# A change to a kernel

A Trainium2 kernel in raw Bass. Each change is traced through the code before it is run; then its result is given, and at the end why.

## The inputs

From the reference program:

~~~python
D_MODEL = 1024
BATCH = 1
SEQ = 1024
DEPTH = 1
PLE_DIM = 256
ATTN_HEADS = 8
ATTN_KV_HEADS = 2
ATTN_HEAD_DIM = 64
ATTN_GROUPS = ATTN_HEADS // ATTN_KV_HEADS
WINDOW = 128
ATTN_BLOCK = 128
ROPE_THETA = 10000.0
DN_HEADS = 4
DN_HEAD_DIM = 128
DN_CONV = 4
DN_CHUNK = 64
D_FF = 4 * D_MODEL
EPS = 1e-6
ATTN_Q = ATTN_HEADS * ATTN_HEAD_DIM
ATTN_KV = ATTN_KV_HEADS * ATTN_HEAD_DIM
DN_W = DN_HEADS * DN_HEAD_DIM
MIX_WIDTH = ATTN_Q + DN_W
SPLIT_SIZES = (ATTN_Q, ATTN_KV, ATTN_KV, DN_W, DN_W, DN_W, DN_W, DN_HEADS, DN_HEADS)
D_IN = sum(SPLIT_SIZES)
CONV_CH = 3 * DN_W
D_MIX = D_MODEL
POOL_WINDOWS = (2, 4, 8, 16)
POOL_GROUPS = len(POOL_WINDOWS)
POOL_CH = 64
POOL_WIDTH = POOL_GROUPS * POOL_CH
MAX_WIN = max(POOL_WINDOWS)
HGRN_WIDTH = D_MIX - POOL_WIDTH
HGRN_HEAD_DIM = 128
HGRN_HEADS = HGRN_WIDTH // HGRN_HEAD_DIM
CHUNK = 64
D_FF_2 = 4 * D_MODEL
RMS_EPS = 1e-5
IN_WIDTH = POOL_WIDTH + 4 * HGRN_WIDTH
_drawn_inputs = setup_inputs
def setup_inputs(seed=0):
    out = dict(first_inputs(seed))
    for name, value in second_inputs(seed + 1).items():
        if name != "x":
            out[name + "_2"] = value
    return out
def setup_inputs(seed=0):
    import zlib
    import numpy as np
    out = dict(_drawn_inputs(seed))
    spreads = {}
    factors = {'norm_mix': 3.431,
     'dn_norm': 5.731,
     'sinks': 64.0,
     'norm_mlp': 8.507,
     'norm_ple': 200.0,
     'p': 6.068,
     'w_ple_gate': 8.0,
     'w_ple_proj': 6.09}
    for name, (base, spread) in spreads.items():
        noise = np.random.default_rng([zlib.crc32(name.encode()), seed]).standard_normal(out[name].shape)
        drawn = base * np.exp(spread * noise) if base else spread * noise
        out[name] = __import__('jax').numpy.asarray(drawn.astype(out[name].dtype))
    for name, factor in factors.items():
        out[name] = (out[name] * factor).astype(out[name].dtype)
    return out
~~~

## The kernel

This version passes the check below. Parts that the changes do not touch are left out, as marked.

~~~python
from contextlib import ExitStack
import numpy as np
import concourse.bass as bass
from concourse import mybir
F32 = mybir.dt.float32
F32R = mybir.dt.float32r
I32 = mybir.dt.int32
ACT = mybir.ActivationFunctionType
ALU = mybir.AluOpType
AX_X = mybir.AxisListType.X
P = 128
SEQ = 1024
D = 1024
KT = D // P
HALF = 512
HD = 64
# ... lines 17 to 23 left out
NPAIR = FF // (2 * P)
DCH = 4
U_ORDER, D_ORDER = (1, 7, 5, 6, 2, 3, 4), (1, 2, 6, 5, 3, 7, 4)
U_STEPS, D_STEPS = 7 * (NPAIR - 1), 28 * DCH
STEPS = U_STEPS + D_STEPS
# ... lines 29 to 34 left out
UNITS_OUT = KT + 1
# ... lines 36 to 44 left out
U_MLP2 = U_WO2 + UNITS_OUT
# ... lines 46 to 48 left out
USES_OUT = 2 * KT - 1
# ... lines 50 to 55 left out
V_MLP2 = V_WO2 + USES_OUT
SM = 32
C_IDENT, C_ONES, C_TRI, C_DECAY, C_SMALL = 0, P, 2 * P, 3 * P, 4 * P
C_ROWS = C_SMALL + 6 * SM
C_POOLT = C_ROWS + 3 + 64
C_POOLW = C_POOLT + 2 * 16
C_EPS = C_POOLW + 2
CONSTS = C_EPS + 6
(G_MIX, G_MLP, G_PLE, G_FIN, G_MIX2, G_MLP2, G_FIN2) = range(0, 7 * KT, KT)
# ... lines 65 to 69 left out
P_SCALE = P_SINK + QH
P_HGN = P_SCALE + 2
PARAMS = P_HGN + HG_H
POOL_STEPS = (10, 24)
E_1, E_128, E_2, E_ONE, E_ZERO = range(5)
def constants():
# ... lines 76 to 106 left out
    half = HD // 2
# ... lines 108 to 113 left out
def build(nc, w_stream, w_up, w_down, x_t, p_t, params, pool_w, consts, att_masks, rope_cos, rope_sin, h_spill, h_ops,
          out_t):
    ctx = ExitStack()
    with ctx:
# ... lines 118 to 126 left out
        res = place("res", [P, KT, SEQ])
        x_at = at[0]
        x_hi = place("x_hi", [P, KT, SEQ], F32R)
        out_sq = place("out_sq", [P, KT, SEQ], F32, x_at)
# ... lines 131 to 139 left out
        r_tok = place("r_tok", [P, SEQ])
        tmp = place("tmp", [P, 2, SEQ])
        cst = place("cst", [P, CONSTS])
        par = place("par", [P, PARAMS])
# ... lines 144 to 155 left out
        mid = ctx.enter_context(nc.psum_tensor("mid", [P, 4, HALF], F32))
# ... lines 157 to 166 left out
        LEFT, RIGHT = slice(0, HALF), slice(HALF, SEQ)
# ... lines 168 to 188 left out
        def added(b, c, q, m):
            return (b * DCH + c) * 40 + 4 * sum(DOWN_ADDS[:q]) + (m + 1) * DOWN_ADDS[q]
# ... lines 191 to 217 left out
        def step_index(c, q, m):
            return U_STEPS + 28 * c + 4 * q + m
# ... lines 220 to 230 left out
        QUARTER = SEQ // 4
        norm_sums, norm_log, norm_rows = mid[:, 1, 0:QUARTER], tmp[:, 1, 0:QUARTER], mid[:, :, 0:QUARTER]
# ... lines 233 to 239 left out
        def factors(n):
            return n + 1 if n < 3 else n - 1
# ... lines 242 to 255 left out
        ones = cst[:, C_ONES:C_ONES + P]
# ... lines 257 to 270 left out
        def later(ap, w, j):
            first = (0, 3 * w, 5 * w)[j]
# ... lines 273 to 292 left out
        def from_banks(first_bank, banks, first, n, rows=slice(0, P)):
# ... lines 294 to 310 left out
        sq_done = sem("sq_done")
        acc_done = sem("acc_done")
        norm_psum = sem("norm_psum")
        ln_done = sem("ln_done")
        r_ready = sem("r_ready")
# ... lines 316 to 351 left out
        def _(sp):
            sp.dma_start(state[:, 0:2, :].rearrange("p a b -> p (a b)"), w_stream[0][:, 0:KT * SM]).then_inc(w_loaded[0], 16)
            sp.dma_start(par[:, :], params).then_inc(params_in, 16)
            for j in range(KT):
                sp.dma_start(res[:, j, :], x_t[:, j, :]).then_inc(x_in[j], 16)
# ... lines 357 to 360 left out
                elif j == 3:
                    sp.dma_start(cst[:, :], consts).then_inc(consts_in, 16)
# ... lines 363 to 370 left out
            def mlp(b, u0, prefetch):
# ... lines 372 to 376 left out
                def load_h(o):
# ... lines 378 to 380 left out
                    if o < 2:
                        sp.wait_ge(s["step_done"], b * STEPS + LAST_PAIR + 1)
                    else:
                        sp.wait_ge(s["h_lo"], (b * 7 * DCH + o - 1) * 4)
# ... lines 385 to 409 left out
                for i in range(1, NPAIR):
                    g = b * STEPS + 7 * (i - 1)
                    if i < NPAIR - 1:
                        sp.wait_ge(s["part_lo"], g + 4)
# ... lines 414 to 416 left out
                        sp.wait_ge(s["part_lo"], g + 5)
                        load_up(i + 1, A12)
                        if i == 1:
                            store_h22(0)
                            store_h11(0)
                            sp.wait_ge(s["part_lo"], g + 7)
# ... lines 423 to 425 left out
                    else:
                        load_h(0)
                        store_rest(i - 1, (2, 7))
                        sp.wait_ge(s["step_done"], g + 3)
# ... lines 430 to 434 left out
                    if 1 < i < NPAIR - 1:
                        sp.wait_ge(s["part_lo"], g + 7)
# ... lines 437 to 439 left out
                sp.wait_ge(s["step_done"], b * STEPS + LAST_PAIR + 6)
# ... lines 441 to 445 left out
                sp.wait_ge(s["part_lo"], b * STEPS + U_STEPS)
                for k, unit in enumerate(prefetch):
                    sp.dma_start(w_raw[:, unit % 2, :], w_stream[unit]).then_inc(w_loaded[unit % 2], 16)
                for c in range(DCH):
                    more = c < DCH - 1
                    def parts_used(q):
                        sp.wait_ge(s["part_lo"], b * STEPS + step_index(c, q, 3) + 1)
# ... lines 453 to 455 left out
                    if more:
                        sp.wait_ge(s["down_sum"], (b * DCH + c + 1) * 16)
# ... lines 458 to 467 left out
                        parts_used(6)
                        load_down(c + 1, A22)
                        load_h(7 * c + 9)
            units(4, U_PROJ)
            mlp(0, U_MLP1, (U_PROJ, U_PROJ + 1))
            units(U_PROJ + 2, UNITS - 1)
# ... lines 474 to 483 stand in the diff
            def split(slot, loaded, started, n):
                pool.wait_ge(w_loaded[slot], loaded)
                pool.wait_ge(unit_started, started)
                nc.gpsimd.tensor_tensor(idle[:, 0:1], idle[:, 1:2], idle[:, 1:2], ALU.add)
                for part in PIECES:
                    ins = nc.gpsimd.tensor_scalar(w_hi[:, slot, part], w_raw[:, slot, part], 1.0, None, ALU.mult)
# ... lines 490 to 496 left out
            def units(first, last):
                with pool.Fori(first // 2, last // 2) as i:
# ... lines 499 to 507 left out
            def mlp(b, u0):
                for g in range(STEPS):
                    if b == 0 and g == PROJ_SPLIT:
                        proj_lo()
                    pool.wait_ge(s["part_hi"], b * STEPS + g + 1)
                    low, high, raw = half_slot(w_lo, u0, g), half_slot(w_hi, u0, g), weight_source(u0, g)
                    for n in range(HALF // P):
                        part = slice(n * P, (n + 1) * P)
                        ins = nc.gpsimd.tensor_tensor(low[:, part], raw[:, part], high[:, part], ALU.subtract)
                    ins.then_inc(s["part_lo"], 1)
            units(2, U_PROJ)
            mlp(0, U_MLP1)
# ... lines 520 to 528 left out
        def _(pe):
            def mm(out, w, x, start, stop):
                return nc.tensor.matmul(out, w, x, start=start, stop=stop)
# ... lines 532 to 594 left out
            def sum_rows(out2, src, sem_out):
                for b in range(2):
                    ins = mm(out2[:, b * HALF:(b + 1) * HALF], ones, src[:, b * HALF:(b + 1) * HALF], True, True)
                ins.then_inc(sem_out, 1)
            def quarter_sums(bank, src, sem_out, first=0):
                for q in range(4):
                    ins = mm(mid[32 * q:32 * q + 32, bank, first:first + QUARTER], ones[:, 0:32],
                             src[:, q * QUARTER:(q + 1) * QUARTER], True, True)
                ins.then_inc(sem_out, 1)
            def quarter_rows(first, src, sem_out):
                for q in range(4):
                    ins = mm(mid[:, q, first:first + QUARTER], ones[32 * q:32 * q + 1, :], src[32 * q:32 * q + 1, 0:QUARTER],
                             True, True)
                ins.then_inc(sem_out, 1)
            def square_sum(n, j, sq):
                pe.wait_ge(sq_done, n * KT + j + 1)
                for q in range(4):
                    ins = mm(norm_sums[32 * q:32 * q + 32, :], ones[:, 0:32], sq[:, q * QUARTER:(q + 1) * QUARTER],
                             j == 0, j == KT - 1)
                ins.then_inc(acc_done, 1)
            def log_rows(n):
                pe.wait_ge(ln_done, factors(n))
                for q in range(4):
                    ins = mm(norm_rows[:, q, :], ones[32 * q:32 * q + 1, :], norm_log[32 * q:32 * q + 1, :], True, True)
                ins.then_inc(norm_psum, 1)
# ... lines 620 to 624 left out
            def high_first(unit, use, t, x_count, full=pair_full):
                if t < KT:
                    pe.wait_ge(hi_done, x_count + t)
                    part_of_product(unit, use, unit % 2, use % 2, [t], KT, 0, P, X_HI, X_LO, passes=(0, 2), full=full, final=1)
                if t >= X_LAG:
                    pe.wait_ge(x_ready, x_count + t - X_LAG)
                    part_of_product(unit, use, unit % 2, use % 2, [t - X_LAG], KT, 0, P, X_HI, X_LO, passes=(1,), full=full,
                                    final=1)
            def proj_with_norm(unit, use, n, squares, x_count, full=pair_full):
                for t in range(KT + X_LAG):
                    high_first(unit, use, t, x_count, full)
                    if t in (1, 4):
                        for j in range(0 if t == 1 else 4, 4 if t == 1 else KT):
# ... lines 638 to 643 stand in the diff
                    whi, wlo = half_slot(w_hi, u0, g), half_slot(w_lo, u0, g)
                    hi, lo = x
                    out = bank(g, v0)
                    cols = [slice(j * P, (j + 1) * P) for j in range(4)]
                    if not lo_last:
                        for j in range(4):
                            if lo_ready is not None:
                                pe.wait_ge(*lo_ready(j))
                            mm(out, whi[:, cols[j]], hi[:, j, :], j == 0, False)
                            mm(out, whi[:, cols[j]], lo[:, j, :], False, False)
                        pe.wait_ge(s["part_lo"], b * STEPS + g + 1)
                        for j in range(4):
                            ins = mm(out, wlo[:, cols[j]], hi[:, j, :], False, j == 3)
                    else:
                        for j in range(4):
                            pe.wait_ge(*hi_ready(j))
                            mm(out, whi[:, cols[j]], hi[:, j, :], j == 0, False)
                        pe.wait_ge(s["part_lo"], b * STEPS + g + 1)
                        for j in range(4):
                            mm(out, wlo[:, cols[j]], hi[:, j, :], False, False)
                        for j in range(4):
                            pe.wait_ge(*lo_ready(j))
                            ins = mm(out, whi[:, cols[j]], lo[:, j, :], False, j == 3)
                    ins.then_inc(s["step_done"], 1)
                proj_with_norm(u0, v0, norm, [mix[:, j, :] for j in OUT_ORDER], split * KT + 1, full=s["up_full"])
                proj(u0 + 1, v0 + 1, u0 + 1, v0 + 1, full=s["up_full"])
                def bank_read(g):
                    old = g - 8
                    if g == 0:
                        pe.wait_ge(r_ready, factor_ready(norm))
# ... lines 674 to 681 left out
                    elif old >= U_STEPS:
                        old -= U_STEPS
                        pe.wait_ge(s["down_add"], added(b, old // 28, old % 28 // 4, old % 4))
                for i in range(1, NPAIR):
                    for k, p in enumerate(U_ORDER):
# ... lines 687 to 692 left out
                for c in range(DCH):
                    for q in range(7):
                        o = 7 * c + q
                        for m in range(4):
                            hi_ready = lo_ready = None
                            lo_last = m == 0 and (c, q) in ((0, 0), (DCH - 1, 6))
                            if m == 0:
                                hi_ready = lambda j: (s["h_hi"], (b * 7 * DCH + o) * 4 + j + 1)
# ... lines 701 to 706 stand in the diff
                if kt == 0:
                    pe.wait_ge(w_split, 1)
                pe.wait_ge(x_in[kt], 16)
                for q in range(4):
                    ins = mm(mid[SM * q:SM * (q + 1), 2, QUARTER:2 * QUARTER], gate_w[:, kt, :],
                             res[:, kt, q * QUARTER:(q + 1) * QUARTER], kt == 0, kt == KT - 1)
# ... lines 713 to 717 left out
            for kt in range(KT + LAG):
# ... lines 719 to 723 left out
                if SUMS <= kt < KT:
                    for j in range(kt if kt > SUMS else 0, kt + 1):
                        square_sum(0, j, mix[:, j, :])
# ... lines 727 to 730 left out
                if kt == KT:
                    log_rows(0)
            pe.wait_ge(evacuated, 1)
            pe.wait_ge(r_ready, 1)
# ... lines 735 to 742 left out
            mm(mid[:, 0, 256:288], tri, small[:, 32:64], True, True).then_inc(s["gcum_psum"], 1)
            att_unit(5)
            att_unit(6)
            def scores(n):
# ... lines 747 to 749 left out
                for j in range(GRP):
                    for kv in range(KVH):
                        rows, bank = slice(kv * HD, kv * HD + HD), 2 * kv + j // 2
# ... lines 753 to 812 left out
            def dn_head(h):
# ... lines 814 to 877 left out
                def block_products(first_bank, banks, first, wanted, n, sem_out):
# ... lines 879 to 919 left out
                for c in range(CH):
                    cs = slice(c * P, (c + 1) * P)
                    if c:
                        pe.wait_ge(s["state_new"], bump(h, CH - 1, c))
                        mm(mid[:, 2, 0:P], A[6][:, cs], state[:, c % 2, :], True, True).then_inc(s["scan_psum"], 1)
# ... lines 925 to 931 left out
                    if c < CH - 1:
                        mm(mid[:, 2, P:2 * P], B[0][:, cs], state[:, 3, :], True, True).then_inc(s["scan_psum"], 1)
# ... lines 934 to 953 left out
            def first_proj(m):
                use, pair = V_PROJ + m, (V_PROJ + m) % 2
                if m == 0:
                    pe.wait_ge(w_split, U_PROJ + 1)
                    pe.wait_ge(s["down_add"], added(0, DCH - 1, 6, 0))
                elif m == 1:
                    pe.wait_ge(s["down_add"], added(0, DCH - 1, 6, 2))
# ... lines 961 to 997 left out
            for t in range(KT + POOL_LAG):
                if t < KT:
                    pe.wait_ge(hi_done, 4 * KT + t + 1)
                    part_of_product(U_POOL, V_POOL, U_POOL % 2, V_POOL % 2, [t], KT, 0, P, X_HI, X_LO, passes=(0, 2),
                                    final=1)
                if t >= POOL_LAG:
                    pe.wait_ge(x_ready, 4 * KT + 1 + t - POOL_LAG)
                    part_of_product(U_POOL, V_POOL, U_POOL % 2, V_POOL % 2, [t - POOL_LAG], KT, 0, P, X_HI, X_LO, passes=(1,),
                                    final=1)
                if t == KT:
                    pe.wait_ge(acc_done, 5 * KT - 4)
                    pe.wait_ge(sq_done, 5 * KT)
                    for n, sources in enumerate(((SUM_H, SQ_H, LAST_SQ[0]), (SUM_HG, SQ_HG, LAST_SQ[1]))):
                        for i, squares in enumerate(sources):
# ... lines 1012 to 1014 left out
                            if i:
                                ins.then_inc(acc_done, 1)
# ... lines 1017 to 1037 left out
            def hg_head(h):
# ... lines 1039 to 1090 left out
                for c in range(CH):
                    for d in range(3):
                        k0, q0 = c * P + d * SM, c * 192 + (0, 96, 160)[d]
                        ins = mm(mid23[SM * d:SM * (d + 1), k0 + SM:(c + 1) * P], HG_K[2][:, k0:k0 + SM],
# ... lines 1095 to 1098 left out
                for c in range(CH - 1):
                    ins = mm(mid01[:, c * P:(c + 1) * P], B[1][:, c * P:(c + 1) * P], B[0][:, c * P:(c + 1) * P],
# ... lines 1101 to 1105 left out
                for c in range(CH):
                    cs = slice(c * P, (c + 1) * P)
                    if c:
                        pe.wait_ge(s["hstate"], bump(h, CH - 1, c))
                        mm(mid23[:, cs], hg_state(h)[:, cs], B[3][:, cs], True, False)
                    ins = mm(mid23[:, cs], B[0][:, cs], B[2][:, cs], c == 0, True)
# ... lines 1112 to 1114 left out
                quarter_sums(0, tmp[:, 0, :], s["hsum_psum"])
                fill(places[4], places[5])
                if last:
                    hg_rows(h)
                    fill(places[5], 48)
            for h in range(HG_H):
# ... lines 1121 to 1130 stand in the diff
            def a(out, in_, func, sem_out, **kw):
                return nc.scalar.activation(out, in_, func, **kw).then_inc(sem_out, 1)
            def norm_ln(n, e):
                act.wait_ge(acc_done, (n + 1) * KT)
                a(norm_log, norm_sums, ACT.Ln, ln_done, scale=1.0 / D, bias=eps(e))
            def norm_exp(n):
                act.wait_ge(norm_psum, factors(n))
                a(r_tok.rearrange("p (q t) -> p q t", q=4), norm_rows, ACT.Exp, r_ready, scale=-0.5)
            def gain_hi(gain, j):
                a(x_hi[:, j, :], res[:, j, :], ACT.Identity, hi_done, scale=par[:, gain + j:gain + j + 1])
            nc.scalar.preload_act_table_set("natural_log_exp_and_others")
            act.wait_ge(params_in, 16)
            for j in range(KT):
# ... lines 1144 to 1148 left out
                a(mix[:, j, :], res[:, j, :], ACT.Square, sq_done)
            act.wait_ge(consts_in, 16)
            norm_ln(0, E_1)
            norm_exp(0)
# ... lines 1153 to 1164 left out
            a(small[:, 128:160], small[:, 128:160], ACT.Exp, s["gate_act"], scale=-1.0)
            act.wait_ge(s["gate_act"], 1)
            a(small[:, 128:160], small[:, 128:160], ACT.Ln, s["gate_act"], bias=eps(E_ONE))
            a(stat[:, 0:DN_H], par[:, P_ALOG:P_ALOG + DN_H], ACT.Exp, s["gate_act"])
# ... lines 1169 to 1234 left out
            def dn_head(h):
# ... lines 1236 to 1247 left out
                for n in range(2):
                    a(sums[n], mid[:, 3, n * QUARTER:(n + 1) * QUARTER], ACT.Ln, s["dn_act"], scale=(float(P), 1.0)[n],
                      bias=eps((E_128, E_1)[n]))
# ... lines 1251 to 1283 left out
                for d in (0, 2):
                    rows = slice(SM * d, SM * (d + 1))
# ... lines 1286 to 1309 left out
            def mlp(b, u0, v0, n, e, gain, before, halfway, next_weights, ending):
                g0 = b * STEPS
                def t_base(p):
                    for j in range(4):
                        dst, half = (h_out[4 + j], RIGHT) if p == 7 else (h_out[j], LEFT)
# ... lines 1315 to 1319 left out
                def part_hi(g):
# ... lines 1321 to 1326 left out
                    else:
# ... lines 1328 to 1330 left out
                        else:
                            act.wait_ge(s["down_sum"], 16 * (b * DCH + c) + {2: 3 * m + 3, 3: 3 * m + 1, 4: 13 + m, 5: 3 * m + 2}[q])
# ... lines 1333 to 1336 left out
                    else:
                        act.wait_ge(s["step_done"], g0 + slot_user(g) + 1)
# ... lines 1339 to 1347 left out
                def h_hi(o, j):
                    c, q = divmod(o, 7)
                    act.wait_ge(h_raw_in[o % 2], 16 * (b * 7 * DCH // 2 + o // 2 + 1))
                    used = {0: (c - 1, 5), 1: (c - 1, 4), 2: (c - 1, 6), 3: (c, 0), 4: (c, 1), 5: (c, 3), 6: (c, 2)}[q]
                    last = step_index(*used, 3) if used[0] >= 0 else LAST_PAIR + {0: 1, 1: 4, 2: 3}[q]
                    act.wait_ge(s["step_done"], g0 + last + 1)
# ... lines 1354 to 1356 left out
                norm_ln(n, e)
                t_hi(7)
                norm_exp(n)
# ... lines 1360 to 1367 left out
                for g in range(STEPS):
                    i, k = 1 + g // 7, g % 7
                    if g < U_STEPS and k == 0:
                        act.wait_ge(s["step_done"], g0 + g + 1)
# ... lines 1372 to 1374 left out
                    for ahead in {0: (), U_STEPS + 2: (), U_STEPS + 3: (3, 4), U_STEPS + 5: (), U_STEPS + 6: (3, 4)}.get(g, (4,)):
                        if g + ahead < STEPS:
# ... lines 1377 to 1386 left out
                    if g >= U_STEPS - 1 and g < STEPS - 1:
                        for o, j in down_pieces(g + 1 - U_STEPS):
                            h_hi(o, j)
                    if g == step_index(1, 0, 0):
                        before()
                    elif g in (step_index(2, 0, 0), step_index(2, 3, 0)):
# ... lines 1393 to 1399 stand in the diff
                            act.wait_ge(s["u2_added"], 12 * (b + 1))
                            act.wait_ge(s["h_lo"], (b + 1) * 28 * DCH)
                        if m == 4:
                            act.wait_ge(s["part_lo"], g0 + STEPS)
                            act.wait_ge(s["step_done"], g0 + step_index(DCH - 1, 4, 3) + 1)
                        ending(m)
# ... lines 1406 to 1414 left out
            def proj_hi(n):
                slot = (U_PROJ + n) % 2
                act.wait_ge(w_loaded[slot], (U_PROJ // 2 + 1) * 16)
                if n == 0:
                    act.wait_ge(s["step_done"], U_STEPS)
                    a(PROJ_HI, w_raw[:, slot, :].rearrange("p (n j) -> p n j", n=2), ACT.Copy, w_hi_done)
                    return
                act.wait_ge(s["step_done"], STEPS)
                act.wait_ge(s["part_lo"], STEPS)
                a(w_hi[:, slot, :], w_raw[:, slot, :], ACT.Copy, w_hi_done)
            def ple_square(j):
                if j >= 4:
                    gain_hi(G_PLE, j)
                a(PLE_SQ[j], res[:, j, :], ACT.Square, sq_done)
            mlp(0, U_MLP1, V_MLP1, 1, E_1, G_MLP, load_p, p_hi, proj_hi, ple_square)
# ... lines 1430 to 1432 left out
            norm_ln(2, E_1)
            norm_exp(2)
            def two_squares(m):
                act.wait_ge(res_done, m + 1)
                if 1 <= m < KT - 1:
                    act.wait_ge(acc_done, 3 * KT + 2 * m)
# ... lines 1439 to 1441 left out
                act.dma_start(h_spill[:, m, :], res[:, m, :]).then_inc(spilled, 16)
# ... lines 1443 to 1462 left out
            act.wait_ge(acc_done, 5 * KT - 2)
# ... lines 1464 to 1489 left out
            def hg_head(h):
# ... lines 1491 to 1540 left out
                for d in range(3):
                    tokens = slice(SM * (d + 1), P)
# ... lines 1543 to 1551 left out
                a(tmp[:, 0, :], mid23, ACT.Square, s["ho_act"])
                sums = tmp[:, 0, 0:QUARTER]
                act.wait_ge(s["hsum_psum"], bump(h, 2, 1))
                a(sums, mid[:, 0, 0:QUARTER], ACT.Ln, s["ho_act"], scale=1.0 / P, bias=eps(E_2))
                act.wait_ge(s["ho_act"], bump(h, 3, 2))
                a(sums, sums, ACT.Exp, s["ho_act"], scale=-0.5)
            hg_decay(0)
            for j in range(2):
                act.wait_ge(s["pool_psum"], j + 1)
                a(mix[:, j, :], mid01 if j == 0 else mid23, ACT.Copy, s["pool_out"],
                  scale=par[:, P_SCALE + j:P_SCALE + j + 1])
            hg_key(0)
# ... lines 1564 to 1573 stand in the diff
                return nc.vector.tensor_tensor(out, a, b, op).then_inc(sem_out, 1)
            def gain_lo(gain, j, n):
                dve.wait_ge(hi_done, n + 1)
                nc.vector.scalar_tensor_tensor(x_lo[:, j, :], res[:, j, :], par[:, gain + j:gain + j + 1],
                                               x_hi[:, j, :], ALU.mult, ALU.subtract).then_inc(x_ready, 1)
            def take(use, parity, dst):
                dve.wait_ge(pair_full, use + 1)
                tt(dst, pairs[:, parity % 2, :], r_tok[:, :], ALU.mult, evacuated)
# ... lines 1582 to 1584 left out
            nc.vector.tensor_scalar(LESS_SINK, par[:, P_SINK:P_SINK + QH], -1.0, None, ALU.mult).then_inc(s["stat_set"], 1)
# ... lines 1586 to 1588 left out
            tt(gate_w, gate_w, along(par[:, G_MIX:G_MIX + KT], SM), ALU.mult, w_split)
# ... lines 1590 to 1611 left out
            dve.wait_ge(r_ready, 1)
            dve.wait_ge(pair_full, 1)
            for q in range(4):
                rows, tokens = slice(SM * q, SM * (q + 1)), slice(q * QUARTER, (q + 1) * QUARTER)
# ... lines 1616 to 1738 left out
            def dn_head(h):
# ... lines 1740 to 1787 left out
                def scale(k):
# ... lines 1789 to 1858 left out
                for d in range(2):
                    rows = slice(SM * d, SM * (d + 1))
# ... lines 1861 to 1875 left out
                for c in range(CH):
                    cs = slice(c * P, (c + 1) * P)
# ... lines 1878 to 1903 left out
            def residual_out(v_out, n, gain, split, res7, reloads):
                dve.wait_ge(x_in[KT - 1], 16 * reloads)
                for pos, m in enumerate(OUT_ORDER):
                    dve.wait_ge(pair_full, v_out + KT + pos)
                    tt(res[:, m, :], res7 if m == KT - 1 else mix[:, m, :], pairs[:, (v_out + KT - 1 + pos) % 2, :],
                       ALU.add, evacuated)
                    if pos == KT - 2:
# ... lines 1911 to 1916 stand in the diff
                    n = b * 16 + 4 * T_ORDER.index(p)
                    for j in range(4):
                        g1, g2 = par[:, gain + j:gain + j + 1], par[:, gain + 4 + j:gain + 5 + j]
                        if p in (7, 5):
                            dve.wait_ge(s["t_base"], b * 8 + 4 * T_ORDER.index(p) + j + 1)
                        elif p == 6:
# ... lines 1923 to 1926 left out
                        out, src, g, less = {7: (h_out[4 + j], res[:, 4 + j, RIGHT], g2, h_out[4 + j]),
                                             5: (h_out[j], res[:, j, RIGHT], g1, h_out[j]),
                                             6: (h_out[4 + j], res[:, 4 + j, RIGHT], g2, h_out[j]),
                                             4: (h_out[4 + j], res[:, 4 + j, LEFT], g2, h_out[4 + j])}[p]
# ... lines 1931 to 1937 left out
                def up_sum(i, k):
                    n = quads + i - 1
                    if k == 0:
                        dve.wait_ge(quad_in[A11], up_loaded(b, i))
                        dve.wait_ge(quad_in[A21], up_loaded(b, i))
                        if i > 1:
                            dve.wait_ge(s["part_lo"], g0 + 7 * (i - 2) + 6)
# ... lines 1945 to 1948 left out
                    elif k == 2:
                        dve.wait_ge(s["part_lo"], g0 + 7 * (i - 1) + 1)
                        dve.wait_ge(s["up_sum"], 4 * n + 2)
                        tt(up_raw(u0, A11), up_raw(u0, A21), up_raw(u0, A11), ALU.subtract, s["up_sum"])
                    else:
                        dve.wait_ge(quad_in[A12], up_loaded(b, i))
                        dve.wait_ge(s["part_lo"], g0 + 7 * (i - 1) + 2)
# ... lines 1956 to 1975 left out
                def up_step(i, k):
                    n, g = 7 * (quads + i - 1), 7 * (i - 1)
                    if k >= 3:
                        dve.wait_ge(s["step_done"], g0 + g + k + 1)
# ... lines 1980 to 2019 left out
                def h_lo(o, j):
                    q = o % 7
                    dve.wait_ge(s["h_hi"], (b * 7 * DCH + o) * 4 + j + 1)
                    tt(DOWN_X[q][1][:, j, :], H_RAW[o % 2][:, j, :], DOWN_X[q][0][:, j, :], ALU.subtract, s["h_lo"])
                def down_sums(c, m):
                    n = (b * DCH + c) * 16 + 3 * m
                    w11, w21, w22, s1 = W_RAW[A11][:, m, :], W_RAW[A21][:, m, :], W_RAW[A22][:, m, :], S1_DOWN[:, m, :]
                    if m == 0:
                        for z in (A11, A21, A22):
                            dve.wait_ge(quad_in[z], down_loaded(b, c))
                        dve.wait_ge(s["step_done"], g0 + U_STEPS)
                    if c:
                        dve.wait_ge(s["part_lo"], g0 + step_index(c - 1, 3, m) + 1)
                    tt(s1, w21, w22, ALU.add, s["down_sum"])
                    tt(w21, w11, w21, ALU.subtract, s["down_sum"])
                    dve.wait_ge(s["part_lo"], g0 + step_index(c, 0, m) + 1)
                    dve.wait_ge(s["down_sum"], n + 1)
                    tt(w11, s1, w11, ALU.subtract, s["down_sum"])
                def down_sum4(c, m):
                    n = (b * DCH + c) * 16
                    dve.wait_ge(s["part_lo"], g0 + step_index(c, 1, m) + 1)
# ... lines 2041 to 2043 left out
                    tt(res[:, tile_, half], res[:, tile_, half], quad[m], ALU.add, s["u2_added"])
                def down_step(c, q, m):
# ... lines 2046 to 2049 left out
                    dve.wait_ge(s["step_done"], g0 + g + 1)
                    if q in (1, 4, 6):
                        dve.wait_ge(s["down_add"], added(b, c, q - 1, m))
                    if last and q >= 4:
                        dve.wait_ge(s["u2_added"], b * 12 + (2 * m + 1, 8 + m + 1, 2 * m + 2)[q - 4])
                    if q == 0 and c == 0:
                        dve.wait_ge(s["up_h"], (b + 1) * NPAIR * 4 - (2, 0, 1, 3)[m])
                        nc.vector.tensor_copy(quad[m], bank(g, v0)).then_inc(s["down_add"], 1)
# ... lines 2058 to 2061 left out
                    elif q in (3, 4):
                        add(c12, s["down_add"])
                    elif q in (5, 6):
                        add(c21, s["down_add"])
                    if q in (3, 5):
                        add(c22, s["down_add"])
                    if last and q == 3:
                        dve.wait_ge(s["down_add"], added(b, c, q, m))
                        add_u2(m, m, RIGHT)
                        add_u2(m, 4 + m, LEFT)
                    elif last and q == 4:
                        add_u2(m, 4 + m, RIGHT)
                def first_y(k):
                    n, half, dst = ((1, RIGHT, H22), (0, LEFT, H11), (0, RIGHT, H12), (1, LEFT, H21))[k]
                    relu_r(0, k, pairs[:, (v0 + n) % 2, half], dst)
# ... lines 2077 to 2086 left out
                dve.wait_ge(r_ready, factor_ready(norm))
# ... lines 2088 to 2096 left out
                for g in range(U_STEPS):
                    up_step(1 + g // 7, g % 7)
                    if g in range(LAST_PAIR + 2, LAST_PAIR + 6):
                        h_lo(0, g - LAST_PAIR - 2)
                    if g == U_STEPS - 1:
                        for o, j in down_pieces(0):
# ... lines 2103 to 2108 stand in the diff
                    elif d == 1:
                        h_last_sum(NPAIR - 1)
                    if d < D_STEPS - 1:
                        for o, j in down_pieces(d + 1):
                            h_lo(o, j)
                    if 3 <= d % 28 <= 6:
# ... lines 2115 to 2126 left out
            mlp(0, U_MLP1, V_MLP1, 1, G_MLP, p_lo)
            dve.wait_ge(s["part_lo"], STEPS)
            for m in range(KT):
                if m >= 1:
                    ple_lo(m - 1)
                if m >= 4:
                    dve.wait_ge(acc_done, 2 * KT + m - 3)
# ... lines 2134 to 2136 left out
            dve.wait_ge(r_ready, 3)
            def two_adds(m):
                for n, (total, sq) in enumerate(((SUM_H, SQ_H), (SUM_HG, SQ_HG))):
                    k = 3 * KT + 2 * m + n
                    dve.wait_ge(sq_done, k + 1)
                    if m == 0:
                        nc.vector.tensor_copy(total, sq).then_inc(acc_done, 1)
                    else:
                        dve.wait_ge(acc_done, k)
                        tt(total, total, sq, ALU.add, acc_done)
            def gain12_lo(tiles_):
                for j in tiles_:
# ... lines 2149 to 2169 left out
            dve.wait_ge(acc_done, 5 * KT)
# ... lines 2171 to 2173 left out
            dve.wait_ge(r_ready, 4)
# ... lines 2175 to 2182 left out
            for j in range(2):
                dve.wait_ge(evacuated, V_POOL + j + 1)
                src = B[j]
                for n in range(2 + 2 * j):
                    w = 1 << n
                    last = n == 1 + 2 * j
                    rows = hi_ if last else slice(0, P)
                    dst = B[2 + n]
                    steps[0] += 1
                    nc.vector.tensor_copy(dst[rows, 0:w], src[rows, 0:w]).then_inc(s["pool_step"], 1)
# ... lines 2193 to 2231 left out
            def hg_head(h):
# ... lines 2233 to 2350 left out
                for c in range(1, CH - 1):
                    cs, ns = slice(c * P, (c + 1) * P), slice((c + 1) * P, (c + 2) * P)
# ... lines 2353 to 2367 left out
                    for m in range(5, KT):
                        residual(m)
                    partials(4, 5, 6)
            hg_prologue(0)
            for h in range(HG_H):
                hg_head(h)
# ... lines 2374 to 2383 stand in the diff
        return a.reshape(-1, P, a.shape[-1]).transpose(1, 0, 2)
    def unit(w, cols):
        return tiles(w[:, cols]).reshape(P, 1024)
    def span(start, n=P):
        return np.arange(start, start + n)
    units = []
    w = x["w_in"][0]
    head_pairs = [np.concatenate([span(j * HD, HD), span((GRP + j) * HD, HD)]) for j in range(GRP)]
    gates = np.zeros((P, D), w.dtype)
# ... lines 2393 to 2398 left out
    rows = np.concatenate(head_pairs + [span(512, 512)])
    def out_units(w):
        return [unit(w, span(P * m)) for m in range(KT)] + [w[(KT - 1) * P:]]
    units += out_units(x["w_o"][0][rows])
    ups, downs = [], []
    def mlp_units(up, down):
        hid = FF // P
        ups.append(np.stack([unit(up, span(P * t)) for t in range(2, hid)]))
        w = down.reshape(DCH, 4, 2, P, 2, 4, P)
        downs.append(np.stack([np.stack([w[c, :, k, :, m].transpose(1, 2, 0, 3).reshape(P, 2048)
                                         for m in range(2) for k in range(2)]) for c in range(DCH)]))
# ... lines 2410 to 2421 left out
    for col, name in ((G_MIX, "norm_mix"), (G_MLP, "norm_mlp"), (G_PLE, "norm_ple"), (G_FIN, "norm_final"),
                      (G_MIX2, "norm_mix_g_2"), (G_MLP2, "norm_mlp_g_2"), (G_FIN2, "final_norm_g_2")):
# ... lines 2424 to 2454 left out
    aps = {k: nc.dram_tensor(k, v.shape, F32, kind="ExternalInput").ap() for k, v in arrays.items()}
    aps["h_spill"] = nc.dram_tensor("h_spill", (P, KT + 1, SEQ), F32, kind="Internal").ap()
    aps["h_ops"] = nc.dram_tensor("h_ops", (7, P, NPAIR, HALF), F32, kind="Internal").ap()
    aps["out_t"] = nc.dram_tensor("out_t", (P, KT, SEQ), F32, kind="ExternalOutput").ap()
# ... lines 2459 to 2467 left out
~~~

## The check

Each version is built for the chip and then run in the instruction-level simulator with its race detector on. The run must end, and the outputs must be finite and agree with the reference within bounds. A version can fail by a data race, a semaphore race, a deadlock, NaN or inf, wrong values, a read of memory that it has not written, or a refusal by the build. The simulator fills memory that was never written with NaN and refuses most reads of bytes that still belong to an earlier tile. The race detector takes semaphore waits and drains, with what follows from them, as order. Queue order serves between TensorE's matmuls and transposes, except in the row-tile case below; on another engine it does not order a compute instruction's write after an earlier compute instruction's read, whatever the distance. It also counts as data races, when nothing orders them, two engines on one PSUM bank and 32-partition quadrant, reads included; two matmuls from different row tiles of one tiling mode into one bank and quadrant; and two Pool instructions in which different Q7 cores both read or both write the same 16 partitions, the cores being counted from each operand's start partition. A wait on an engine's compute instruction covers its earlier compute instructions. Most reads of SBUF or PSUM bytes last written under another tensor's name are refused, padding included.

## Change 1, to the kernel above

~~~diff
--- before.py
+++ after.py
@@ -474,10 +474,11 @@
             sp.wait_ge(w_split, UNITS - 2)
             sp.dma_start(w_raw[:, 0, :], w_stream[UNITS - 1]).then_inc(w_loaded[0], 16)
             mlp(1, U_MLP2, ())
-            for j in range(KT):
-                sp.wait_ge(s["out_ready"], j + 1)
-                sp.dma_start(out_t[:, j, :], res[:, j, :]).then_inc(s["out_stored"], 16)
-            sp.wait_ge(s["out_stored"], 16 * KT)
+            for n, half in enumerate((RIGHT, LEFT)):
+                for j in range(KT):
+                    sp.wait_ge(s["out_ready"], n * KT + j + 1)
+                    sp.dma_start(out_t[:, j, half], res[:, j, half]).then_inc(s["out_stored"], 16)
+            sp.wait_ge(s["out_stored"], 16 * 2 * KT)
         @block.gpsimd
         def _(pool):
             PIECES = [slice(n * QUARTER, (n + 1) * QUARTER) for n in range(4)]
@@ -638,6 +639,18 @@
                             square_sum(n, j, squares[j])
                     elif t == KT - 1:
                         log_rows(n)
+            def out_sums(first, tiles_, n):
+                for j in tiles_:
+                    pe.wait_ge(sq_done, 6 * KT + (j + 1 if j < 4 else 4 * n + j + 1))
+                    for q in (first, first + 1):
+                        ins = mm(norm_sums[32 * q:32 * q + 32, :], ones[:, 0:32], out_sq[:, j, q * QUARTER:(q + 1) * QUARTER],
+                                 j == 0, j == KT - 1)
+                ins.then_inc(acc_done, 1)
+            def out_rows(first, n):
+                pe.wait_ge(ln_done, factors(6) + n)
+                for q in (first, first + 1):
+                    ins = mm(norm_rows[:, q, :], ones[32 * q:32 * q + 1, :], norm_log[32 * q:32 * q + 1, :], True, True)
+                ins.then_inc(norm_psum, 1)
             def mlp(b, u0, v0, norm, split):
                 def step(g, x, hi_ready, lo_ready, lo_last=False):
                     pe.wait_ge(s["part_hi"], b * STEPS + g + 1)
@@ -701,6 +714,11 @@
                                 lo_ready = lambda j: (s["h_lo"], (b * 7 * DCH + o) * 4 + j + 1)
                             bank_read(step_index(c, q, m))
                             step(step_index(c, q, m), DOWN_X[q], hi_ready, lo_ready, lo_last)
+                            if b and (c, q, m) == (DCH - 1, 6, 1):
+                                pe.wait_ge(s["down_add"], added(b, c, 5, 0))
+                                out_sums(2, (0, 1, 2, 3, 4, 5, 6, 7), 0)
+                            elif b and (c, q, m) == (DCH - 1, 6, 2):
+                                out_rows(2, 0)
             def att_unit(n):
                 proj(n, n, n, n + 1)
             def gate_tile(kt):
@@ -1121,10 +1139,9 @@
                 hg_head(h)
             output_rest(U_WO2, V_WO2, 5 * KT + 1)
             mlp(1, U_MLP2, V_MLP2, 5, 6)
-            pe.wait_ge(s["down_add"], added(1, DCH - 1, 5, 0))
-            for j in range(KT):
-                square_sum(6, j, out_sq[:, j, :])
-            log_rows(6)
+            out_sums(0, (0, 1, 2, 3, 4, 5, 6, 7), 1)
+            pe.wait_ge(s["down_add"], added(1, DCH - 1, 6, 3))
+            out_rows(0, 1)
         @block.scalar
         def _(act):
             n_sq = [0]
@@ -1393,7 +1410,9 @@
                         halfway(int(g == step_index(2, 3, 0)))
                     elif g in (PROJ_SPLIT - 4, STEPS - 1):
                         next_weights(int(g == STEPS - 1))
-                    if g >= step_index(DCH - 1, 5, 0):
+                    if b and g >= step_index(DCH - 1, 5, 0):
+                        ending(g)
+                    elif g >= step_index(DCH - 1, 5, 0):
                         m = g - step_index(DCH - 1, 5, 0)
                         act.wait_ge(s["down_add"], added(b, DCH - 1, 4 if m < 4 else 6, m % 4))
                         if m == 0:
@@ -1564,10 +1583,48 @@
             for h in range(HG_H):
                 hg_head(h)
             split_last(5, V_WO2, "hg_o_step", 2 * HG_H + 1, G_MLP2)
-            mlp(1, U_MLP2, V_MLP2, 5, E_2, G_MLP2, lambda: None, lambda n: None, lambda n: None,
-                lambda j: a(out_sq[:, j, :], res[:, j, :], ACT.Square, sq_done))
-            norm_ln(6, E_2)
-            norm_exp(6)
+            def out_square(j, half):
+                a(out_sq[:, j, half], res[:, j, half], ACT.Square, sq_done)
+            def out_log(n):
+                rows = slice(64, P) if n == 0 else slice(0, 64)
+                act.wait_ge(acc_done, 6 * KT + n + 1)
+                a(norm_log[rows, :], norm_sums[rows, :], ACT.Ln, ln_done, scale=1.0 / D,
+                  bias=cst[rows, C_EPS + E_2:C_EPS + E_2 + 1])
+            def out_r(n):
+                half, banks = ((RIGHT, slice(2, 4)), (LEFT, slice(0, 2)))[n]
+                act.wait_ge(norm_psum, factors(6) + n)
+                a(r_tok[:, half].rearrange("p (q t) -> p q t", q=2), norm_rows[:, banks, :], ACT.Exp, r_ready, scale=-0.5)
+            def out_norm(g):
+                def final(q, m):
+                    act.wait_ge(s["down_add"], added(1, DCH - 1, q, m))
+                m = g - step_index(DCH - 1, 5, 0)
+                if m == 0:
+                    act.wait_ge(s["u2_added"], 24)
+                    act.wait_ge(s["h_lo"], 2 * 28 * DCH)
+                if m < 4:
+                    final(4, m)
+                    out_square(m, slice(0, SEQ))
+                elif m == 4:
+                    act.wait_ge(s["part_lo"], STEPS + step_index(DCH - 1, 5, 3) + 1)
+                    for k in range(4):
+                        final(5, k)
+                        out_square(4 + k, RIGHT)
+                elif m == 5:
+                    act.wait_ge(s["step_done"], STEPS + step_index(DCH - 1, 4, 3) + 1)
+                    for k in range(2):
+                        final(6, k)
+                        out_square(4 + k, LEFT)
+                    out_log(0)
+                elif m == 6:
+                    out_r(0)
+                    final(6, 2)
+                    out_square(6, LEFT)
+                else:
+                    final(6, 3)
+                    out_square(7, LEFT)
+            mlp(1, U_MLP2, V_MLP2, 5, E_2, G_MLP2, lambda: None, lambda n: None, lambda n: None, out_norm)
+            out_log(1)
+            out_r(1)
         @block.vector
         def _(dve):
             def tt(out, a, b, op, sem_out):
@@ -1911,6 +1968,9 @@
                         gain_lo(gain, 0, split * KT)
                 for j in range(1, KT):
                     gain_lo(gain, j, split * KT + j)
+            def out_half(j, half):
+                nc.vector.scalar_tensor_tensor(res[:, j, half], res[:, j, half], par[:, G_FIN2 + j:G_FIN2 + j + 1],
+                                               r_tok[:, half], ALU.mult, ALU.mult).then_inc(s["out_ready"], 1)
             def mlp(b, u0, v0, norm, gain, p_lo):
                 g0, quads = b * STEPS, b * (NPAIR - 1)
                 def t_sums(p):
@@ -2103,6 +2163,10 @@
                             h_lo(o, j)
                 for d in range(D_STEPS):
                     c, q, m = d // 28, d % 28 // 4, d % 4
+                    if b and d == D_STEPS - 1:
+                        dve.wait_ge(r_ready, 6)
+                        for j in range(3):
+                            out_half(j, RIGHT)
                     down_step(c, q, m)
                     if d == 0:
                         h_sums(NPAIR - 1)
@@ -2374,10 +2438,11 @@
             dve.wait_ge(normed, KT)
             residual_out(V_WO2, 5, G_MLP2, 6, HG_RES7, 3)
             mlp(1, U_MLP2, V_MLP2, 5, G_MLP2, lambda n: None)
-            dve.wait_ge(r_ready, 6)
+            for j in range(3, KT):
+                out_half(j, RIGHT)
+            dve.wait_ge(r_ready, 7)
             for j in range(KT):
-                nc.vector.scalar_tensor_tensor(res[:, j, :], res[:, j, :], par[:, G_FIN2 + j:G_FIN2 + j + 1], r_tok[:, :],
-                                               ALU.mult, ALU.mult).then_inc(s["out_ready"], 1)
+                out_half(j, LEFT)
 def program(inputs, bacc):
     x = {k: np.asarray(v) for k, v in inputs.items()}
     def tiles(a):
~~~

### Trace

1. The hunks in order.
   - SP: the output goes out as 16 half-row DMAs, `out_ready` 1..16, `out_stored` 256.
   - PE helpers: `out_sums` (`norm_sums` = mid bank 1, two quadrants per call) and `out_rows` (two mid banks per call).
   - PE loop: for b=1 the right-half sums follow step (3,6,1), and the right-half rows follow (3,6,2).
   - PE tail: left-half sums, then rows.
   - ACT loop: b=1 calls `ending(g)` without the old waits.
   - ACT helpers: `out_square`, `out_log`, `out_r`, `out_norm` on `out_sq`, `tmp`, `r_tok`, mid banks.
   - DVE: `out_half`, three calls before the last down step, thirteen after the MLP.

2. Square counts. Base is 6*KT = 48. ACT at m=0..3 squares whole tiles (49..52). At m=4 it squares tiles 4..7 RIGHT (53..56), at m=5 tiles 4,5 LEFT (57,58), at m=6 tile 6 LEFT (59), at m=7 tile 7 LEFT (60). `out_sums(2, ..., 0)` waits 48+j+1: 49, 53 at j=4, 56 at j=7. `out_sums(0, ..., 1)` waits 49..52 for j<4 and 48+4+j+1 after: 57 at j=4, 60 at j=7. All match.

3. Other counts. `ins.then_inc(acc_done, 1)` stands after the tile loop, so it gives 49 and 50; `out_log` waits `6 * KT + n + 1`, the same. The old norm 5 reached 48 and norm 6 waited 56, so the base agrees. `factors(6)` = 5, and the new waits are 5 and 6 for both `ln_done` and `norm_psum`. The old final DVE wait was `r_ready` 6; now there are two, 6 and 7. `factors` and `r_ready` differ by one because the joint norms 3 and 4 have their own path.

4. Are the right tiles final when squared? Tiles 0..3 wait `final(4, m)` as before. For tiles 4..7 RIGHT, `if q in (3, 5): add(c22, ...)` makes q=5 the last c22 addition, while q=6 adds only to c21. The waits `(2 * m + 1, 8 + m + 1, 2 * m + 2)[q - 4]` pair q=5 with `add_u2(m, 4 + m, RIGHT)` and q=6 with the `4 + m, LEFT` one. So c22 is tiles 4..7 RIGHT and c21 is LEFT. `final(5, k)` counts both additions of q=5. Every U2 addition is covered by `u2_added` 24. Each half is final when squared.

5. Do the mid banks collide? The old code guarded bank 1 with `added(1, DCH - 1, 5, 0)`. Taking NPAIR as 16, U_STEPS is 105, so (3,5,0) is step 209, residue 1 in the eight-bank rotation shown by `old = g - 8`. Then (5,1), (5,2) are mid banks 2 and 3, (6,0..2) are residues 5..7 in `pairs`, and (6,3) at 216 is mid bank 0. The PLE waits on (6,0) and (6,2) for the two pairs agree with this. The body of `bank` is left out, so the map is an inference.
   - Right sums: bank 1, partitions 64..127, after the read of (5,0) by `pe.wait_ge(s["down_add"], added(b, c, 5, 0))`.
   - Right rows: banks 2,3. `ln_done` 5 follows ACT's `final(6, 1)`, hence the DVE reads of (5,1) and (5,2).
   - Left rows: banks 0,1. The (6,3) read is covered by `added(1, DCH - 1, 6, 3)`, and ACT's bank-1 reads by `ln_done` 6.

6. Can left sums collide with ACT's `out_log(0)`? Left sums write bank 1 quadrants 0,1; that ACT reads quadrants 2,3. PE had also waited `ln_done` 5 before. The Trainium skill's PSUM page makes `first_mm` clear only the written quadrants of a bank, so starting the left groups leaves the right sums whole. Row tiles in `out_rows` at partitions 32q go to different banks q. No conflict.

7. Is there a cycle at the inserted PE waits? After (6,1) PE needs `sq_done` 56, so ACT m=4, so DVE (5,3), so PE step (5,3), already issued. The weight halves for (6,2) and (6,3) are prepared with `ahead` 4, at ACT iterations (5,2) and (5,3), before m=4. DVE finishes d=109 and d=110 with no new wait. ACT m=5 needs (6,1) and `acc_done` 49, both earlier on PE. PE issues (6,2), then rows; ACT m=6 starts with `out_r(0)`. DVE at d=111 waits `r_ready` 6, which needs nothing of d=111. Then (6,3) is added, ACT m=7 squares tile 7, and PE finishes the left sums. The chain is acyclic.

8. DVE scaling in place. `out_half(j, RIGHT)` overwrites res that ACT squared and that DVE itself last added to. ACT waited on the DVE `down_add` values 4 and 5 and on `u2_added`, squared, then raised `r_ready` 6; a wait on ACT's compute instruction covers its earlier compute instructions. So write-after-read and same-engine read-after-write both close. d=111 touches tile 7 LEFT, not RIGHT. LEFT follows `r_ready` 7, after all (6,k) squares. Before the first MLP's end b=0 takes the `elif`, unchanged.

9. SP. RIGHT gives `out_ready` 1..8 and LEFT 9..16, in DVE order, matching `n * KT + j + 1`. The DMA reads RIGHT while DVE writes LEFT: disjoint bytes. The total is 16*16 = 256 with one final full wait.

10. Operands. `rows` starts at 64 or 0 with 64 partitions for in, out and bias. `norm_rows[:, slice(2, 4), :]` is [P, 2, 256], the same as the rearranged half of `r_tok`. All 64 log rows were written, 32 per quarter, by `ones[:, 0:32]`. ACT may read PSUM. Legal.

11. `out_sq` shares bytes with the buffer at `at[0]`. Does the earlier write of tiles 4..7 RIGHT meet a live operand? The old code waited `part_lo` for all steps and `step_done` (4,3) before tile 4. Now `part_lo` goes only through (5,3), and the writes follow `final(5, k)`. From `h_hi`, the q=4 operand buffer is last used by (4,3); `final(5, 0)` already implies that step, so the later explicit wait costs nothing. From `down_sums` and SP's `parts_used(6)` before `load_down(c + 1, A22)`, Pool's reads for q=6 are of raw A22. Overlap of A22 with tiles 4..7 would be a race; raw A21, A12, A11 and S1 are finished by (5,3). The placement lines are left out, so this is open.

12. Does writing `tmp[:, 1]` at m=5 or `r_tok` RIGHT at m=6 meet a down operand? DVE's printed uses of `r_tok` are in `take`, before this MLP, and in `out_half`, after `r_ready` 6 or 7. Only the q=6 operand, A22 and the weight halves remain live there, and no printed line puts them in `tmp` or `r_tok`. The aliases are left out.

13. Weighing. Counts, finality of halves, bank guards and the cross-engine cycle all close. The riskiest new access is the early square into `out_sq` tiles 4..7 RIGHT; the line meant to close it is `act.wait_ge(s["part_lo"], STEPS + step_index(DCH - 1, 5, 3) + 1)` together with `final(5, k)`. It holds if raw A22 lies elsewhere. If it fails, a data race comes first. The printed lines favour a pass.

Verdict before the run: it passes the check (chance of passing: 68 in 100).

### Result

The version passed the check. It also gave the right result on a Trainium2 chip.

## Why change 1 passed

A near version failed with a data race:

~~~text
PsumBankConflict: PSUM bank conflict (core 0): PE WRITE(mid) and the earlier DVE READ(mid) both use PSUM bank 5, partitions 64-95, and nothing orders them: the earlier instruction is DVE instruction #2407 and engine PE is only synchronized with DVE instructions through #2405.
Prior Instruction I-26787 : DVE TensorTensor out=[dt.float32@res_49_set+4608:[[8192, 128], [1, 512]]] in=[dt.float32@res_49_set+4608:[[8192, 128], [1, 512]], dt.float32@mid_set+512:[[2048, 128], [1, 512]]] op=AluOpType.add  update:S[down_add]++1
[cut]
~~~

From that version to this one:

~~~diff
--- before.py
+++ after.py
@@ -716,4 +716,5 @@
                             step(step_index(c, q, m), DOWN_X[q], hi_ready, lo_ready, lo_last)
                             if b and (c, q, m) == (DCH - 1, 6, 1):
+                                pe.wait_ge(s["down_add"], added(b, c, 5, 0))
                                 out_sums(2, (0, 1, 2, 3, 4, 5, 6, 7), 0)
                             elif b and (c, q, m) == (DCH - 1, 6, 2):
~~~

The easiest place to break was the early right-half sum. `norm_sums` is bank 1 of `mid`, and `out_sums(2, ...)` starts writing its quadrants from partition 64 while the down product is still running. The result of down step (5,0) lies in that same bank.

The near version lacks only `pe.wait_ge(s["down_add"], added(b, c, 5, 0))`. Its message names a DVE read at `mid_set+512`, which is bank 1 of `mid`. The DVE output is `res` at 4608 = 4*1024 + 512, so tile 4, right half. That is the c22 addition of (5,0). The other party is a PE write on partitions 64-95, the quadrant of q = 2, so likely the first right-sum matmul.

Without the line, that matmul at j = 0 waits only for `sq_done` 49. This follows ACT's waits on `u2_added` 24, whose last addition belongs to (4,3), and on the (4,0) additions, not on (5,0). The later wait for 56 at j = 7 comes too late for the first write. PE was ordered only through DVE #2405, and the read is #2407.

The deciding rule is in the message and in the Trainium skill's PSUM page: two engines on one bank and quadrant need an order, reads included. The restored wait covers both additions of (5,0), c22 among them.

The trace in hindsight. Step 5 decided it: it placed (5,0) in bank 1 and quoted the wait that guards it. The message confirms that residue: 105 + 84 + 20 = 209, and 209 mod 8 = 1.

Step 8 is false where it says "ACT waited on the DVE `down_add` values 4 and 5". Those are q indices. With the additions per q read from the code (2 at q = 5, 10 in all), `final(5, 3)` waits for 280 + 28 + 8 = 316. The ordering it claims still holds.

Steps 5, 11 and 12 rested on left-out lines: the body of `bank`, the placement of raw A22, and the aliases of `tmp` and `r_tok`. The pass settles the two placement doubts for the simulator's check; the chip run shows right values only.

To carry over. When a reduction is moved up among matmuls that rotate through PSUM banks, find which earlier result last used its bank. Check that the wait on that result's read stands before the reduction's first matmul, since a wait on its inputs may cover only an older read.
